# A change to a kernel

A Trainium2 kernel in Tile. Each change is traced through the code before it is run; then its result is given, and at the end why.

## The inputs

From the reference program:

~~~python
D_MODEL = 1024
BATCH = 1
SEQ = 512
DEPTH = 1
GRID_W = 64
CTX_LEN = 256
EPS = 1e-6
MLA_HEADS = 8
MLA_NOPE = 64
MLA_ROPE = 32
MLA_V_HEAD = 64
MLA_Q_LORA = 384
MLA_KV_LORA = 256
MLA_WIDTH = MLA_HEADS * MLA_V_HEAD
MLA_SCALE = (MLA_NOPE + MLA_ROPE) ** -0.5
ROPE_AXIS_DIM = MLA_ROPE // 2
ROPE_THETA = 10000.0
Q_BLOCK = 128
GLA_HEADS = 4
GLA_HEAD_K = 128
GLA_HEAD_V = 128
GLA_KEY = GLA_HEADS * GLA_HEAD_K
GLA_VALUE = GLA_HEADS * GLA_HEAD_V
GLA_QSCALE = GLA_HEAD_K ** -0.5
GATE_RANK = 16
GATE_NORM = 16.0
GLA_CHUNK = 64
D_FF = 2816
CONV_W = 3
IN_SPLITS = (MLA_Q_LORA, MLA_KV_LORA, MLA_ROPE, GLA_KEY, GLA_KEY, GLA_VALUE, GLA_VALUE, 2 * GATE_RANK, 2 * D_MODEL)
IN_COLS = sum(IN_SPLITS)
kernel_name = "hybrid_mla_gla_convglu_dit"
_drawn_inputs = setup_inputs
def setup_inputs(seed: int = 0) -> dict:
    key = jax.random.key(seed)
    ks = jax.random.split(key, 24)
    f32 = jnp.float32
    def normal(k, shape, s=1.0):
        return s * jax.random.normal(k, shape, f32)
    def dense(k, shape, fan_in, gain=1.0):
        return normal(k, shape, gain * fan_in ** -0.5)
    def norm_gain(k, shape):
        return 1.0 + normal(k, shape, 0.05)
    return {
        "x": normal(ks[0], (BATCH, SEQ, D_MODEL)),
        "c": normal(ks[1], (BATCH, D_MODEL)),
        "ctx": normal(ks[2], (BATCH, CTX_LEN, D_MODEL)),
        "c_ctx": normal(ks[3], (D_MODEL,)),
        "w_ada": dense(ks[4], (DEPTH, D_MODEL, 6 * D_MODEL), D_MODEL, 0.5),
        "b_ada": normal(ks[5], (DEPTH, 6 * D_MODEL), 0.01),
        "norm1_g": norm_gain(ks[6], (DEPTH, D_MODEL)),
        "w_in": dense(ks[7], (DEPTH, D_MODEL, IN_COLS), D_MODEL),
        "q_norm_g": norm_gain(ks[8], (DEPTH, MLA_Q_LORA)),
        "w_uq": dense(ks[9], (DEPTH, MLA_Q_LORA, MLA_HEADS * (MLA_NOPE + MLA_ROPE)), MLA_Q_LORA),
        "kv_norm_g": norm_gain(ks[10], (DEPTH, MLA_KV_LORA)),
        "w_ukv": dense(ks[11], (DEPTH, MLA_KV_LORA, MLA_HEADS * (MLA_NOPE + MLA_V_HEAD)), MLA_KV_LORA),
        "gla_w_decay": dense(ks[12], (DEPTH, 2, GATE_RANK, GLA_KEY), GATE_RANK),
        "gla_b_decay": normal(ks[13], (DEPTH, 2, GLA_KEY), 0.1),
        "gla_norm_g": norm_gain(ks[14], (DEPTH, GLA_HEAD_V)),
        "w_br_mla": dense(ks[15], (DEPTH, MLA_WIDTH, D_MODEL), MLA_WIDTH),
        "w_br_gla": dense(ks[16], (DEPTH, GLA_VALUE, D_MODEL), GLA_VALUE),
        "w_out": dense(ks[17], (DEPTH, D_MODEL, D_MODEL), D_MODEL),
        "norm2_g": norm_gain(ks[18], (DEPTH, D_MODEL)),
        "w_up": dense(ks[19], (DEPTH, D_MODEL, 2 * D_FF), D_MODEL),
        "conv_w": dense(ks[20], (DEPTH, CONV_W, CONV_W, D_FF), CONV_W * CONV_W),
        "conv_b": normal(ks[21], (DEPTH, D_FF), 0.01),
        "w_down": dense(ks[22], (DEPTH, D_FF, D_MODEL), D_FF),
        "final_g": norm_gain(ks[23], (D_MODEL,)),
    }
def setup_inputs(seed=0):
    import zlib
    import numpy as np
    out = dict(_drawn_inputs(seed))
    spreads = {}
    factors = {'ctx': 3.775,
     'c_ctx': 3.183,
     'b_ada': 5.415,
     'norm1_g': 4.866,
     'q_norm_g': 8.0,
     'w_uq': 4.111,
     'kv_norm_g': 8.0,
     'gla_w_decay': 3.211,
     'gla_b_decay': 8.0,
     'gla_norm_g': 8.0,
     'norm2_g': 3.533,
     'conv_b': 43.178}
    for name, (base, spread) in spreads.items():
        noise = np.random.default_rng([zlib.crc32(name.encode()), seed]).standard_normal(out[name].shape)
        drawn = base * np.exp(spread * noise) if base else spread * noise
        out[name] = jnp.asarray(drawn.astype(out[name].dtype))
    for name, factor in factors.items():
        out[name] = (out[name] * factor).astype(out[name].dtype)
    return out
~~~

## The kernel

This version passes the check below. Parts that the changes do not touch are left out, as marked.

~~~python
from contextlib import ExitStack
import numpy as np
import concourse.bass as bass
import concourse.tile as tile
from concourse import mybir
from concourse._compat import with_exitstack
F32 = mybir.dt.float32
F32R = mybir.dt.float32r
I32 = mybir.dt.int32
AF = mybir.ActivationFunctionType
ALU = mybir.AluOpType
AX = mybir.AxisListType
T = 512
C = 256
D = 1024
KT = 8
NH = 8
GH = 4
FF = 2816
NF = FF // 128
EPS = 1e-6
ATT_SCALE = 96.0 ** -0.5
GQ_SCALE = 128.0 ** -0.5
CQ, CKV, CKR, CGQ, CGK, CGV, CGR, CLOW, CGA, CGB = (
    0, 384, 640, 672, 1184, 1696, 2208, 2720, 2752, 3776)
ROWS = [("c", 8), ("c_ctx", 8), ("norm1_g", 8), ("b_ada", 48), ("q_norm_g", 3), ("kv_norm_g", 2),
# ... lines 27 to 32 left out
NROWS = _r
NROW1 = ROW0["q_norm_g"]
def _constants():
    k = {}
    i = np.arange(128)
    ident = np.eye(128, dtype=np.float32)
    twice_diag = np.ones((128, 128), np.float32) + ident
    below = ((i[:, None] % 64) < i[None, :64]).astype(np.float32)
    sel = np.zeros((128, 2), np.float32)
# ... lines 42 to 58 left out
NCONST = 128 * 2 + 64 + 2
@with_exitstack
def block_kernel(ctx: ExitStack, tc: tile.TileContext, p, out):
    nc = tc.nc
    V, A, G, PE, SY = nc.vector, nc.scalar, nc.gpsimd, nc.tensor, nc.sync
    cnt = [0]
    def tl(pool, shape, dt, tag, bufs=None):
        cnt[0] += 1
        kw = {} if bufs is None else {"bufs": bufs}
        return pool.tile(shape, dt, name=f"{tag}_{cnt[0]}", tag=tag, **kw)
    cpool = ctx.enter_context(tc.tile_pool(name="cpool", bufs=1))
    small = ctx.enter_context(tc.tile_pool(name="small", bufs=2))
    s4 = ctx.enter_context(tc.tile_pool(name="s4", bufs=30))
    st = ctx.enter_context(tc.tile_pool(name="st", bufs=4))
    psp = ctx.enter_context(tc.tile_pool(name="psp", bufs=4, space=bass.MemoryType.PSUM))
    A.preload_act_table_set("natural_log_exp_and_others")
    def pb():
        return tl(psp, [128, 512], F32, "pb", 4)
    def p2():
        return tl(psp, [128, 1024], F32, "p2", 2)
    def S4(shape, dt=F32R):
        return tl(s4, shape, dt, "s4")
    def S4f():
        return S4([128, 1024], F32)
    def sm(n, tag, bufs=2):
        return tl(small, [128, n], F32, tag, bufs)
    def raw_tile():
        return tl(st, [128, 1024], F32, "raw", 3)
    def whl():
        return tl(st, [128, 1024], F32R, "whi", 4), tl(st, [128, 1024], F32R, "wlo", 4)
    def f(ap):
        return ap.bitcast(F32)
    def tt(eng, out_, a, b, op):
        return eng.tensor_tensor(out=out_, in0=a, in1=b, op=op)
    def sub(eng, out_, a, b):
        eng.tensor_tensor(out=out_, in0=a, in1=b, op=ALU.subtract)
    def split(hi, lo, src, eng=None):
        A.copy(hi, src)
        sub(eng or G, lo, src, f(hi))
    def mm3(o, sh, sl, mh, ml, first, last):
        PE.matmul(o, lhsT=sh, rhs=mh, start=first, stop=False)
        PE.matmul(o, lhsT=sh, rhs=ml, start=False, stop=False)
        PE.matmul(o, lhsT=sl, rhs=mh, start=False, stop=last)
    def mm(o, a, b, first=True, last=True):
        PE.matmul(o, lhsT=a, rhs=b, start=first, stop=last)
    def k3(t_, k, n):
        return t_[:, 0:k * n].rearrange("p (k n) -> p k n", k=k)
    def grp(ap, a):
        return ap.rearrange("p (a b) -> p a b", a=a)
    def rep(ap, a):
        return ap.rearrange("p (a b) -> p a b", a=1).broadcast_to([ap.shape[0], a, ap.shape[1]])
    def each(ap, n):
        return ap.rearrange("p (a b) -> p a b", b=1).broadcast_to([ap.shape[0], ap.shape[1], n])
    def rstd(ss, n, inv_n):
        v, r, t = sm(n, f"rv{n}"), sm(n, f"rr{n}"), sm(n, f"rt{n}")
        V.tensor_scalar(out=v, in0=ss, scalar1=inv_n, scalar2=EPS, op0=ALU.mult, op1=ALU.add)
        V.tensor_scalar(out=r.bitcast(I32), in0=v.bitcast(I32), scalar1=-0.5, scalar2=1597463007.0,
                        op0=ALU.mult, op1=ALU.add)
        V.tensor_scalar(out=v, in0=v, scalar1=-0.5, scalar2=None, op0=ALU.mult)
# ... lines 118 to 123 left out
                tt(V, t, t, v, ALU.mult)
                V.scalar_tensor_tensor(out=r, in0=t, scalar=1.5, in1=r, op0=ALU.add, op1=ALU.mult)
        return r
    def rstd_exp(ss, n, inv_n):
        v, r, t = sm(n, f"rv{n}"), sm(n, f"rr{n}"), sm(n, f"rt{n}")
        V.tensor_scalar(out=v, in0=ss, scalar1=-0.5 * inv_n, scalar2=-0.5 * EPS, op0=ALU.mult, op1=ALU.add)
        A.activation(r, v, AF.Ln, scale=-2.0)
        A.activation(r, r, AF.Exp, scale=-0.5)
        if n == 1:
            V.tensor_scalar(out=t, in0=r, scalar1=r, scalar2=v, op0=ALU.mult, op1=ALU.mult)
            V.tensor_scalar(out=r, in0=t, scalar1=1.5, scalar2=r, op0=ALU.add, op1=ALU.mult)
        else:
            tt(V, t, r, r, ALU.mult)
            tt(V, t, t, v, ALU.mult)
            V.scalar_tensor_tensor(out=r, in0=t, scalar=1.5, in1=r, op0=ALU.add, op1=ALU.mult)
        return r
    def view(name):
        return p[name][0].rearrange("(k p) n -> p k n", p=128)
    w_in, w_ada, w_uq, w_ukv = view("w_in"), view("w_ada"), view("w_uq"), view("w_ukv")
    w_brm, w_brg, w_out, w_up, w_down = (view("w_br_mla"), view("w_br_gla"), view("w_out"), view("w_up"),
                                         view("w_down"))
    def load_cols(w, c0, n=128, k0=0, k1=KT):
        r = raw_tile()
        SY.dma_start(out=k3(r, k1 - k0, n), in_=w[:, k0:k1, c0:c0 + n])
        return r
    def split_w(r, n=1024, eng=None):
        h, l = whl()
        split(h[:, 0:n], l[:, 0:n], r[:, 0:n], eng)
        return h, l
    cst = tl(cpool, [128, NCONST], F32, "cst")
    pcol = tl(cpool, [128, 128], F32, "pcol")
    cwT = tl(cpool, [128, 198], F32, "cwT")
    ident = cst[:, 0:128]
    twice_diag = cst[:, 128:256]
    below = cst[:, 256:320]
    sel = cst[:, 320:322]
    ones = tl(cpool, [128, 128], F32, "ones")
    V.memset(ones, 1.0)
    cstat = tl(cpool, [128, KT, 32], F32, "cstat")
    modsh2 = tl(cpool, [128, 8], F32, "modsh2")
    modsc2 = tl(cpool, [128, 8], F32, "modsc2")
    b1sc = tl(cpool, [128, 8], F32, "b1sc")
    b2sc = tl(cpool, [128, 8], F32, "b2sc")
    def cols(name, j, n):
        return pcol[:, ROW0[name] + j:ROW0[name] + j + n]
    def col(name, j):
        return cols(name, j, 1)
    def mod_part(c0, acc, tile_):
        for k0 in (0, 4):
            r3 = k3(tile_(), 4, 256)
            SY.dma_start(out=r3, in_=w_ada[:, k0:k0 + 4, c0:c0 + 256])
            for k in range(4):
                c_ = cstat[:, k0 + k, 0:1]
                if k0 + k == 0:
                    V.tensor_scalar(out=acc, in0=r3[:, k, :], scalar1=c_, scalar2=None, op0=ALU.mult)
                else:
                    V.scalar_tensor_tensor(out=acc, in0=r3[:, k, :], scalar=c_, in1=acc, op0=ALU.mult, op1=ALU.add)
        return acc
    def mod_small(acc, dst, add_cols, mul_cols):
        ps = pb()
        for i in range(2):
            mm(ps[:, i:i + 1], acc[:, i * 128:(i + 1) * 128], ones[:, 0:1])
        tt(V, dst, ps[:, 0:2], add_cols, ALU.add)
        if mul_cols is not None:
            tt(V, dst, dst, mul_cols, ALU.mult)
    def mod_fin(j, acc):
        j2 = 2 * (j % 4)
        if j < 4:
            mod_small(acc, modsh2[:, j2:j2 + 2], cols("b_ada", 24 + j2, 2), None)
        else:
            mod_small(acc, modsc2[:, j2:j2 + 2], b2sc[:, j2:j2 + 2], cols("norm2_g", j2, 2))
    def mp_tile():
        return sm(256, "mp", 1)
    def mod_norm2(j, tile_):
        return mod_part(3072 + j * 256, mp_tile(), tile_)
    def mod_bcast(acc, dst):
        ps = pb()
        mm(ps[:, 0:256], ones, acc)
        tt(V, dst, dst, ps[:, 0:256], ALU.add)
    hTh = [S4([128, 2, 512]) for _ in range(4)]
    hTl = [S4([128, 2, 512]) for _ in range(4)]
    cTh, cTl = [], []
    def lat(kt, a=0, n=512):
        return hTh[kt // 2][:, kt % 2, a:a + n], hTl[kt // 2][:, kt % 2, a:a + n]
    def cxt(kt, a=0, n=256):
        return cTh[kt // 4][:, kt % 4, a:a + n], cTl[kt // 4][:, kt % 4, a:a + n]
    def tok(kt, t):
        return lat(kt, t * 128, 128) if t < 4 else cxt(kt, (t - 4) * 128, 128)
    def proj(w, ps, tokens=lat, n=512):
        wh, wl = k3(w[0], 8, 128), k3(w[1], 8, 128)
        for k in range(KT):
            h_, l_ = tokens(k)
            mm3(ps[:, 0:n], wh[:, k, :], wl[:, k, :], h_, l_, k == 0, k == 7)
    LF = S4([128, 1024])
    lfs = LF[:, 0:768]
    WD = S4([128, 1024])
    wst, smask = WD[:, 0:512], f(WD)[:, 512:1024]
    oT = [None] * 4
    with tc.tile_pool(name="e1", bufs=1) as e1:
        def EK(n=768, dt=F32):
            return tl(e1, [128, n], dt, "kT", 4)
        def EP():
            return tl(e1, [128, 768], F32, "P", 4)
        qtab = tl(e1, [128, 512], F32, "qtab")
        X0 = tl(e1, [128, 512], F32, "X", 1)
        pk, pk2, pw = X0[:, 0:128], X0[:, 128:256], grp(X0[:, 256:512], 2)
        ktab = tl(e1, [128, 512], F32, "pl", 2)
        V.memset(cstat, 0.0)
        G.memset(f(WD), 0.0)
        def load_rows(eng, name, k):
            src = p[name]
            if name == "c_ctx":
                src = src.rearrange("(a b) -> a b", b=128)
            elif name == "gla_b_decay":
                src = src[0].rearrange("x (a b) -> (x a) b", b=128)
            else:
                src = src.rearrange("x (a b) -> (x a) b", b=128)
            r0 = ROW0[name]
            eng.dma_start(out=pk[r0:r0 + k, :] if r0 < NROW1 else pk2[r0 - NROW1:r0 - NROW1 + k, :], in_=src)
        last = [None]
        def in_turn(out_, in_):
            if last[0] is None:
                last[0] = SY.dma_start(out=out_, in_=in_)
            else:
                with tc.issue_after(last[0].ins):
                    last[0] = SY.dma_start(out=out_, in_=in_)
        def load_ada(j):
            a_, b_ = S4([128, 8, 128], F32), k3(raw_tile(), 8, 128)
            in_turn(a_, w_ada[:, :, j * 128:j * 128 + 128])
            in_turn(b_, w_ada[:, :, 1024 + j * 128:1024 + j * 128 + 128])
            return a_, b_
        kvw = [[S4([128, 4, 256]) for _ in range(2)] for _ in range(2)]
        def load_w(j):
            r = EK()
            in_turn(r[:, 0:640], w_in[:, j, CQ:CQ + 640])
            split(kvw[j // 4][0][:, j % 4, :], kvw[j // 4][1][:, j % 4, :], r[:, 384:640])
            return split_w(r, 384)
        def load_x(t):
            x_t = S4([128, 1024], F32)
            src = p["x"][0, t * 128:(t + 1) * 128, :] if t < 4 else p["ctx"][0, (t - 4) * 128:(t - 3) * 128, :]
            in_turn(x_t, src)
            return x_t
        for i_, (name, k) in enumerate(ROWS):
            load_rows((A if i_ < 4 else G), name, k)
        SY.dma_start(out=cst, in_=p["consts"][:, 0:NCONST])
        xs = [load_x(t) for t in range(2)]
        junk = tl(e1, [128, 1024], mybir.dt.bfloat16, "ph", 2)
        def normalise(t0, n):
            ss = sm(n, f"ssx{n}")
            for t in range(n):
                A.activation(junk, xs[t0 + t], AF.Square, accum_out=ss[:, t:t + 1])
            r_ = rstd_exp(ss, n, 1.0 / D)
            with tc.issue_after(stat.ins):
                for t in range(n):
                    V.tensor_scalar(out=xs[t0 + t], in0=xs[t0 + t], scalar1=r_[:, t:t + 1], scalar2=None, op0=ALU.mult)
        ps0 = pb()
        PE.transpose(ps0[:, 0:16], pk[0:16, :], ident[0:16, 0:16])
        cc = pcol[:, 0:16]
        V.tensor_copy(cc, ps0[:, 0:16])
        se, sc_ = sm(16, "se", 1), sm(16, "sc_", 1)
        A.activation(se, cc, AF.Exp, scale=-1.0)
        V.tensor_scalar(out=se, in0=se, scalar1=1.0, scalar2=None, op0=ALU.add)
        V.reciprocal(sc_, se)
        tt(V, cstat[:, :, 0], cc[:, 0:8], sc_[:, 0:8], ALU.mult)
        stat = tt(V, cstat[:, :, 1], cc[:, 8:16], sc_[:, 8:16], ALU.mult)
        ps0 = pb()
        PE.transpose(ps0[:, 0:NROW1], pk[0:NROW1, :], ident[0:NROW1, 0:NROW1])
        V.tensor_copy(pcol[:, 16:NROW1], ps0[:, 16:NROW1])
        for dst, j in ((b1sc, 8), (b2sc, 32)):
            V.tensor_scalar(out=dst, in0=pcol[:, ROW0["b_ada"] + j:ROW0["b_ada"] + j + 8], scalar1=1.0, scalar2=None,
                            op0=ALU.add)
        shc, scc = tl(small, [128, 8, 2], F32, "shc", 1), tl(small, [128, 8, 2], F32, "scc", 1)
        def modulation(j, ada):
            mp = pb()
            for i in range(2):
                for rnd in range(2):
                    for g in range(4):
                        kt = 2 * g + rnd
                        mm(mp[32 * g:32 * g + 32, 128 * i:128 * i + 128], cstat[:, kt, :], ada[i][:, kt, :], rnd == 0,
                           rnd == 1)
            rows = EP()[:, 0:256]
            V.tensor_copy(rows, mp[:, 0:256])
            mm(mp[:, 256:258], rows[:, 0:128], sel)
            mm(mp[:, 258:260], rows[:, 128:256], sel)
            V.tensor_scalar(out=shc[:, j, :], in0=mp[:, 256:258], scalar1=col("b_ada", j), scalar2=None, op0=ALU.add)
            V.tensor_scalar(out=scc[:, j, :], in0=mp[:, 258:260], scalar1=b1sc[:, j:j + 1], scalar2=col("norm1_g", j),
                            op0=ALU.add, op1=ALU.mult)
        def modulated(j, ctx_, t0=0, n=None):
            n = n or (2 if ctx_ else 4)
            tp = pb()
            for t in range(n):
                PE.transpose(tp[:, t * 128:(t + 1) * 128], xs[4 * ctx_ + t0 + t][:, j * 128:(j + 1) * 128], ident)
            ht = EP()
            A.activation(ht[:, 0:128 * n], tp[:, 0:128 * n], AF.Identity, scale=scc[:, j, ctx_:ctx_ + 1],
                         bias=shc[:, j, ctx_:ctx_ + 1])
            h_, l_ = cxt(j) if ctx_ else lat(j, t0 * 128, n * 128)
            V.tensor_copy(h_, ht[:, 0:128 * n])
            sub(G if ctx_ else V, l_, ht[:, 0:128 * n], f(h_))
        def load_misc():
            r = raw_tile()
            r3 = k3(r, 8, 64)
            SY.dma_start(out=r3[:, :, 0:32], in_=w_in[:, :, CKR:CKR + 32])
            SY.dma_start(out=r3[:, :, 32:64], in_=w_in[:, :, CLOW:CLOW + 32])
            mh, ml_ = S4([128, 8, 128]), S4([128, 8, 128])
            src = k3(raw_tile(), 8, 128)
            V.tensor_copy(src[:, :, 0:32], r3[:, :, 0:32])
            sw_o = src[:, :, 32:64].rearrange("p k (a s d) -> p k a s d", a=2, s=2)
# ... lines 331 to 338 left out
        def decay_weights():
            r = raw_tile()
            for d in range(2):
                SY.dma_start(out=r[64 * d:64 * d + 16, 0:512], in_=p["gla_w_decay"][0, d])
            wd2 = S4([128, 2, 512])
            for d in range(2):
                rw = slice(64 * d, 64 * d + 16)
                split(wd2[rw, 0, :], wd2[rw, 1, :], r[rw, 0:512], V)
            for d in range(2):
                rw = slice(64 * d, 64 * d + 16)
                for n in range(3):
                    SY.dma_start(out=f(wst)[64 * d + 16 * n:64 * d + 16 * n + 16, :], in_=f(wd2)[rw, n % 2, :])
# ... lines 351 to 360 left out
        def kv_w(j, k):
            return [kvw[j // 4][i][:, j % 4, k * 128:(k + 1) * 128] for i in range(2)]
        def latents(j, a, b):
            h_, l_ = lat(j, a, b - a)
            f_, l8 = j == 0 and a == 0, j == 7
            for k in range(2):
                mm3(kb_[k][:, a:b], *kv_w(j, k), h_, l_, f_, l8)
            for k in range(3):
                ws = slice(k * 128, (k + 1) * 128)
                mm3(qb_[k][:, a:b], wj[j][0][:, ws], wj[j][1][:, ws], h_, l_, f_, l8)
# ... lines 371 to 374 left out
        for j in range(8):
# ... lines 376 to 390 left out
            if j == 3:
                normalise(4, 2)
                for _ in range(2):
                    cTh.append(S4([128, 4, 256]))
                    cTl.append(S4([128, 4, 256]))
                decay_weights()
            if j >= 4:
# ... lines 398 to 408 left out
            if j >= 1:
                latents(j, 0, 512)
        def spread(ps, r_, n):
            for t in range(n):
                mm(ps[:, t * 128:(t + 1) * 128], r_[:, t:t + 1].broadcast_to([128, 128]), ident)
        def squares(banks, n):
            sq = [EK() for _ in banks]
            for i, (s_, b_) in enumerate(zip(sq, banks)):
                A.activation(s_[:, 0:128 * n], b_, AF.Square)
                if i:
                    tt(V, sq[0][:, 0:128 * n], sq[0][:, 0:128 * n], s_[:, 0:128 * n], ALU.add)
            return sq[0]
        def factors(sq, n, width):
            ss = pb()
            for t in range(n):
                mm(ss[:, t:t + 1], sq[:, t * 128:(t + 1) * 128], ones[:, 0:1])
            return rstd_exp(ss[:, 0:n], n, 1.0 / width)
        kvLh, kvLl, kvC = S4([128, 2, 512]), S4([128, 2, 512]), S4([128, 4, 256])
        def kvl(k, t=None):
            if t is None:
                return (kvLh[:, k, :], kvLl[:, k, :]), (kvC[:, k, :], kvC[:, 2 + k, :])
            if t < 4:
                return kvLh[:, k, t * 128:(t + 1) * 128], kvLl[:, k, t * 128:(t + 1) * 128]
            a = (t - 4) * 128
            return kvC[:, k, a:a + 128], kvC[:, 2 + k, a:a + 128]
        def kv_norm(banks, rk, n, i):
            rp = pb()
            spread(rp, rk, n)
            rb = EP()
            A.copy(rb[:, 0:128 * n], rp[:, 0:128 * n])
            for k in range(2):
                kn = EP()
                V.scalar_tensor_tensor(out=kn[:, 0:128 * n], in0=banks[k], scalar=col("kv_norm_g", k),
                                       in1=rb[:, 0:128 * n], op0=ALU.mult, op1=ALU.mult)
                split(*kvl(k)[i], kn[:, 0:128 * n], V)
        mps = [None, None]
        def misc(i):
            mps[i] = pb()
            tokens, n = ((lat, 512), (cxt, 256))[i]
            for k in range(KT):
                h_, l_ = tokens(k)
                mm3(mps[i][:, 0:n], mwh[:, k, :], mwl[:, k, :], h_, l_, k == 0, k == 7)
            for d in range(2):
                src = mps[i][64 + 32 * d:96 + 32 * d, 0:n]
                hi = lfs[64 * d:64 * d + 32, 512 * i:512 * i + n]
                A.copy(hi, src)
                sub(V, lfs[64 * d + 32:64 * d + 64, 512 * i:512 * i + n], src, f(hi))
        VV = [S4([128, 1024]) for _ in range(6)]
        wvh, wvl = S4([128, 1024]), S4([128, 1024])
        wkh, wkl = whl()
        for k in range(2):
            r = raw_tile()
            SY.dma_start(out=r, in_=w_ukv[:, k, :])
            r4 = r.rearrange("p (h s d) -> p h s d", h=8, s=2)
            for s, (h_, l_) in ((1, (wvh, wvl)), (0, (wkh, wkl))):
                hv, lv = grp(h_[:, k * 512:(k + 1) * 512], 8), grp(l_[:, k * 512:(k + 1) * 512], 8)
                A.copy(hv, r4[:, :, s, :])
                sub(G, lv, r4[:, :, s, :], f(hv))
        wqh, wql = [], []
        for k in range(3):
            r = raw_tile()
            SY.dma_start(out=r[:, 0:768], in_=w_uq[:, k, :])
            r3 = grp(r[:, 0:768], 8)
            h_, l_ = whl()
            h3, l3 = grp(h_, 8), grp(l_, 8)
            A.copy(h3[:, :, 0:96], r3)
            sub(G, l3[:, :, 0:96], r3, f(h3[:, :, 0:96]))
            for z in (h3, l3):
                src = f(z)[:, :, 64:96].rearrange("p h (a s d) -> p h a s d", a=2, s=2)
                dst = z[:, :, 96:128].rearrange("p h (a s d) -> p h a s d", a=2, s=2)
                for s in range(2):
                    V.tensor_copy(dst[:, :, :, s, :], src[:, :, :, 1 - s, :])
            wqh.append(h3)
            wql.append(l3)
        kps = [None]
        def prep_q(h):
            qp = pb()
            for k in range(3):
                mm3(qp, wqh[k][:, h, :], wql[k][:, h, :], qch[k], qcl[k], k == 0, k == 2)
            X = tl(e1, [128, 512], F32, "X", 1)
            tt(V, X, qp, qtab, ALU.mult)
            q2 = S4([128, 2, 512])
            V.tensor_copy(q2[:, 0, :], X)
            sub(V, q2[:, 1, :], X, f(q2[:, 0, :]))
            return q2
        def prep_k(h):
            i, pr = h % 2, h // 2
            if i == 0:
                kp = p2()
                for (a, b, n) in ((0, 512, 0), (512, 768, 1)):
                    for k in range(2):
                        ws = slice(k * 512 + pr * 128, k * 512 + (pr + 1) * 128)
                        mh, ml = kvl(k)[n]
                        mm3(kp[:, a:b], wkh[:, ws], wkl[:, ws], mh, ml, k == 0, k == 1)
                kps[0] = kp
            A.copy(kTh[i][0:64, :], kps[0][64 * i:64 * i + 64, 0:768])
            sub(V, kTl[i][0:64, :], kps[0][64 * i:64 * i + 64, 0:768], f(kTh[i][0:64, :]))
        def values(t):
            ps = pb()
            for k in range(2):
                sh, sl = kvl(k, t)
                mm3(ps, sh, sl, wvh[:, k * 512:(k + 1) * 512], wvl[:, k * 512:(k + 1) * 512], k == 0, k == 1)
            v4 = VV[t].rearrange("p (r b d) -> p r b d", r=4, b=4)
            p4 = ps.rearrange("p (r i d) -> p r i d", r=4, i=2)
            A.copy(v4[:, :, 0::3, :], p4)
            sub(V, v4[:, :, 1:3, :], p4, f(v4[:, :, 0::3, :]))
# ... lines 515 to 556 left out
        def softmax(h, q2):
            i = h % 2
            P = []
            for n in range(4):
                cs = slice(n * 128, (n + 1) * 128)
                sp = p2()
                for (a, b) in ((0, 512), (512, 768)):
                    mm3(sp[:, a:b], q2[:, 0, cs], q2[:, 1, cs], kTh[i][:, a:b], kTl[i][:, a:b], True, True)
                mx, rs = sm(1, "mx", 4), sm(1, "rs", 4)
                V.tensor_reduce(out=mx, in_=sp[:, 0:768], op=ALU.max, axis=AX.X, negate=True)
                pt = EP()
                A.activation(pt, sp[:, 0:768], AF.Exp, bias=mx, accum_out=rs)
                V.reciprocal(rs, rs)
                G.tensor_scalar(out=pt, in0=pt, scalar1=rs, scalar2=1.0, op0=ALU.mult, op1=ALU.mult)
                P.append(pt)
            return P
        def heads_out(h, po):
            i, pr = h % 2, h // 2
            if i == 0:
                oT[pr] = S4([128, 2, 512])
            rw, ro = slice(64 * i, 64 * i + 64), slice(64 - 64 * i, 128 - 64 * i)
            hi, lo = oT[pr][rw, 0, :], oT[pr][rw, 1, :]
            A.copy(hi, po[rw, :])
            rest = tl(e1, [128, 512], F32, "pl", 2)
            A.copy(rest[rw, :], po[ro, :])
            sub(V, lo, po[rw, :], f(hi))
            tt(G, lo, f(lo), rest[rw, :], ALU.add)
        pend = [None]
        def attend(h, P):
            i, pr = h % 2, h // 2
            po = pb()
            vs = slice(h * 128, (h + 1) * 128)
            for half in range(2):
                for kk in range(3):
                    tp = pb()
                    for m in range(2):
                        for n in range(2):
                            PE.transpose(tp[:, m * 256 + n * 128:m * 256 + (n + 1) * 128],
                                         P[2 * half + n][:, (2 * kk + m) * 128:(2 * kk + m + 1) * 128], ident)
                    ph, pl = tl(e1, [128, 512], F32R, "ph", 2), tl(e1, [128, 512], F32R, "pl", 2)
                    c_ = A.copy(ph, tp)
                    if half == 0 and kk == 1 and pend[0] is not None:
                        with tc.issue_after(c_.ins):
                            heads_out(*pend[0])
                    sub(V, pl, tp, f(ph))
                    for m in range(2):
                        kt = 2 * kk + m
                        for x in (ph, pl):
                            mm(po[:, half * 256:(half + 1) * 256], VV[kt][:, vs], x[:, m * 256:(m + 1) * 256],
                               kt == 0 and x is ph, kt == 5 and x is pl)
                    if (h, half, kk) in between:
                        gla_v(0, between.index((h, half, kk)))
            pend[0] = (h, po)
        glav, wv = [], [None, None]
        between = [(5, 1, 2), (6, 0, 2), (6, 1, 2), (7, 0, 1), (7, 0, 2), (7, 1, 0)]
        def gla_v_weights(half):
            wv[half] = []
            for k0 in (0, 4):
                r = raw_tile()
                SY.dma_start(out=k3(r, 4, 256), in_=w_in[:, k0:k0 + 4, CGV + half * 256:CGV + half * 256 + 256])
                h_, l_ = split_w(r)
                for k in range(4):
                    wv[half].append((k3(h_, 4, 256)[:, k, :], k3(l_, 4, 256)[:, k, :]))
        def gla_v(half, t):
            if half == 0 and t % 2 == 0:
                glav.append(S4([128, 2, 512], F32))
            ps = pb()
            for k in range(KT):
                sh, sl = tok(k, t)
                mm3(ps[:, 0:256], sh, sl, *wv[half][k], k == 0, k == 7)
            A.copy(glav[t // 2][:, t % 2, half * 256:half * 256 + 256], ps[:, 0:256])
        for h in range(NH):
            P = softmax(h, q2s[h])
            if h == 0:
                for t in range(2, 6):
                    values(t)
                q2s.append(prep_q(1))
            if h + 1 < NH:
                prep_k(h + 1)
            if h + 2 < NH:
                q2s.append(prep_q(h + 2))
            if h == 5:
                gla_v_weights(0)
            attend(h, P)
            if h == 6:
                part = mod_norm2(0, raw_tile)
            elif h == 7:
                mod_fin(0, part)
                part = mod_norm2(1, raw_tile)
        heads_out(*pend[0])
        gla_v_weights(1)
        for t in range(6):
            gla_v(1, t)
            if t in (1, 3):
                mod_fin((t + 1) // 2, part)
                part = mod_norm2((t + 3) // 2, raw_tile)
        mod_fin(3, part)
    def sigmoid(dst, ps):
        A.activation(dst, ps, AF.Exp, scale=-1.0)
        A.activation(dst, dst, AF.Ln, bias=1.0)
        A.activation(dst, dst, AF.Exp, scale=-1.0)
    yT = [None] * GH
    m1 = [None] * 4
    gt1 = S4([128, 1024], F32)
    G.dma_start(out=gt1, in_=p["b_ada"][0:1, 2048:3072].broadcast_to([128, 1024]))
    with tc.tile_pool(name="egl", bufs=1) as eg:
        G.memset(smask, 1.0)
        G.memset(grp(smask, 4)[:, :, 0:1], 0.0)
        one_c = ones[:, 0:1].broadcast_to([128, 256])
        def E2(tag, n, bufs):
            return tl(eg, [128, 2, n], F32, tag, bufs)
        def w2():
            return tl(eg, [128, 512], F32, "w2", 2)
        def proj_kq(h):
            wk = split_w(load_cols(w_in, CGK + h * 128))
            kp = p2()
            proj(wk, kp)
            proj(wk, kp[:, 512:768], cxt, 256)
            gk = tl(eg, [128, 768], F32, "gk", 1)
            A.copy(gk, kp[:, 0:768])
            wq = split_w(load_cols(w_in, CGQ + h * 128))
            qp = pb()
            proj(wq, qp)
            gq = tl(eg, [128, 512], F32, "gq", 1)
            A.activation(gq, qp, AF.Copy, scale=GQ_SCALE)
            return gk, gq
        def decay(h):
            zp, zc = p2(), [pb(), pb()]
            T1, T2, C1, C2 = E2("T1", 512, 2), E2("T2", 512, 2), E2("C1", 256, 1), E2("C2", 256, 1)
            for d in range(2):
                rw = slice(64 * d, 64 * d + 64)
                wd = wst[rw, h * 128:(h + 1) * 128]
                mm(zp[:, d * 512:(d + 1) * 512], wd, lfs[rw, 0:512])
                mm(zc[d][:, 0:256], wd, lfs[rw, 512:768])
            z2 = (zp[:, 0:512], zp[:, 512:1024])
            c2 = (zc[0][:, 0:256], zc[1][:, 0:256])
# ... lines 693 to 705 left out
            for d, (mi, la, tot) in enumerate(((63, 127, 255), (64, 0, 0))):
                B4 = grp(T1[:, d, :], 4)
                V.tensor_copy(ml[:, 0, 4 * d:4 * d + 4], B4[:, :, mi])
                V.tensor_copy(ml[:, 1, 4 * d:4 * d + 4], B4[:, :, la])
                sub(V, grp(T2[:, d, :], 4), B4, B4[:, :, mi:mi + 1].broadcast_to([128, 4, 128]))
                V.tensor_scalar(out=C2[:, d, :], in0=C1[:, d, :], scalar1=C1[:, d, tot:tot + 1], scalar2=-1.0,
                                op0=ALU.subtract, op1=ALU.mult)
# ... lines 713 to 718 left out
        def g8(t_):
            return t_.rearrange("p d (a b) -> p (d a) b", a=4)
        def apply(kq, dec):
            gk, gq = kq
            T1, T2, C1, C2, ml = dec
            Qp, Qi = S4([128, 2, 512], F32), S4([128, 2, 512], F32)
            tt(G, C1, rep(gk[:, 512:768], 2), C1, ALU.mult)
            tt(V, Qp, rep(gq, 2), T1, ALU.mult)
            tt(V, T2, rep(gk[:, 0:512], 2), T2, ALU.mult)
            tt(V, g8(T1), g8(T2), each(ml[:, 2, :], 128), ALU.mult)
            tt(V, g8(Qi), g8(Qp), each(ml[:, 0, :], 128), ALU.mult)
            return Qp, Qi
        ORDER = ([0, 1, 2, 3], [3, 2, 1, 0])
        def vh(h, t):
            return glav[t // 2][:, t % 2, h * 128:(h + 1) * 128]
        def to_tokens(dec):
            T1, T2, C1, C2, ml = dec
            tp, tc_ = p2(), pb()
            for d in range(2):
                for t in range(2):
                    PE.transpose(tc_[:, d * 256 + t * 128:d * 256 + (t + 1) * 128], C1[:, d, t * 128:(t + 1) * 128], ident)
            V.tensor_copy(C2, grp(tc_, 2))
            for d in range(2):
                for t in ORDER[d][:3]:
                    PE.transpose(tp[:, d * 512 + t * 128:d * 512 + (t + 1) * 128], T1[:, d, t * 128:(t + 1) * 128], ident)
            A.copy(T1[:, 0, 0:384], tp[:, 0:384])
            A.copy(T1[:, 1, 128:512], tp[:, 640:1024])
        def states(h, dec):
            T1, T2, C1, C2, ml = dec
            up = p2()
            St = tl(eg, [128, 2, 4, 128], F32, "S", 1)
            for d in range(2):
                for t in range(2):
                    mm(up[:, d * 512:d * 512 + 128], C2[:, d, t * 128:(t + 1) * 128], vh(h, 4 + t), t == 0, t == 1)
                for n in range(3):
                    t = ORDER[d][n]
                    mm(up[:, d * 512 + (n + 1) * 128:d * 512 + (n + 2) * 128], T1[:, d, t * 128:(t + 1) * 128], vh(h, t))
            for d in range(2):
                A.copy(St[:, d, ORDER[d][0], :], up[:, d * 512:d * 512 + 128])
            for n in range(3):
                for d in range(2):
                    t, t_ = ORDER[d][n], ORDER[d][n + 1]
                    V.scalar_tensor_tensor(out=St[:, d, t_, :], in0=St[:, d, t, :], scalar=ml[:, 1, 4 * d + t:4 * d + t + 1],
                                           in1=up[:, d * 512 + (n + 1) * 128:d * 512 + (n + 2) * 128],
                                           op0=ALU.mult, op1=ALU.add)
            return St
        def output(h, dec, Q, St):
            K = dec[1]
# ... lines 767 to 769 left out
            for t in range(4):
                c0, c1 = slice(t * 128, t * 128 + 64), slice(t * 128 + 64, t * 128 + 128)
                cs = slice(t * 128, t * 128 + 128)
                mm(xp[:, c0], K[:, 1, cs], Qp[:, 1, c0])
                mm(xp[0:64, c1], K[:, 0, c0], Qp[:, 0, c1])
                mm(xp[64:128, c1], K[:, 1, c1], Qp[:, 1, c1])
                ys = slice(t * 64, t * 64 + 64)
                mm(yp[0:64, ys], K[:, 0, c0], Qp[:, 0, c0])
                mm(yp[64:128, ys], K[:, 0, c1], Qp[:, 0, c1])
            Am = w2()
            tt(V, grp(Am, 4), grp(xp, 4), rep(twice_diag, 4), ALU.mult)
            for hf in range(2):
                rw = slice(64 * hf, 64 * hf + 64)
                V.copy_predicated(grp(Am, 4)[rw, :, rw], below.bitcast(I32).rearrange("p (a b) -> p a b", a=1)[rw]
                                  .broadcast_to([64, 4, 64]), grp(yp[rw, :], 4))
            op = pb()
            for t in range(4):
                cs = slice(t * 128, (t + 1) * 128)
                mm(op[:, cs], Qi[:, 0, cs], St[:, 0, t, :], True, False)
                mm(op[:, cs], Qi[:, 1, cs], St[:, 1, t, :], False, False)
                mm(op[:, cs], Am[:, cs], vh(h, t), False, True)
            on = w2()
            A.activation(on, op, AF.Square)
            so = sm(4, "so")
            V.tensor_reduce(out=so, in_=grp(on, 4), op=ALU.add, axis=AX.X)
            ro = rstd_exp(so, 4, 1.0 / 128)
            tt(V, grp(on, 4), grp(op, 4), each(ro, 128), ALU.mult)
            return on
        def gate(h):
            wr = split_w(load_cols(w_in, CGR + h * 128))
            rp = pb()
            proj(wr, rp)
            gr = tl(eg, [128, 512], F32, "gr", 1)
            sigmoid(gr, rp)
            tt(V, gr, rp, gr, ALU.mult)
            return gr
        def gate_out(h, on, gr):
            tp = pb()
            for t in range(4):
                cs = slice(t * 128, (t + 1) * 128)
                PE.transpose(tp[:, cs], on[:, cs], ident)
            V.scalar_tensor_tensor(out=gr, in0=tp, scalar=col("gla_norm_g", 0), in1=gr, op0=ALU.mult, op1=ALU.mult)
            yT[h] = S4([128, 2, 512])
            split(yT[h][:, 0, :], yT[h][:, 1, :], gr, V)
        def merge_mla(j):
            wga = split_w(load_cols(w_in, CGA + j * 128))
            ga = pb()
            proj(wga, ga)
            sg = tl(eg, [128, 512], F32, "sg", 1)
            sigmoid(sg, ga)
            wbm = split_w(load_cols(w_brm, j * 128, k1=4), 512)
            bm = pb()
            for k in range(4):
                mm3(bm, k3(wbm[0], 4, 128)[:, k, :], k3(wbm[1], 4, 128)[:, k, :], oT[k][:, 0, :], oT[k][:, 1, :], k == 0,
                    k == 3)
            if j % 2 == 0:
                m1[j // 2] = S4([128, 2, 512], F32)
            tt(V, m1[j // 2][:, j % 2, :], bm, sg, ALU.mult)
        dec = decay(0)
        kq = proj_kq(0)
        Q = apply(kq, dec)
        gr = gate(0)
        to_tokens(dec)
        for h in range(GH):
            St = states(h, dec)
            on = output(h, dec, Q, St)
            part = mod_part(2048 + h * 256, mp_tile(), S4f)
            if h + 1 < GH:
                dec = decay(h + 1)
                merge_mla(2 * h)
                kq = proj_kq(h + 1)
            else:
                merge_mla(2 * h)
                merge_mla(2 * h + 1)
            gate_out(h, on, gr)
            if h + 1 < GH:
                Q = apply(kq, dec)
                gr = gate(h + 1)
                to_tokens(dec)
                mod_bcast(part, gt1[:, h * 256:(h + 1) * 256])
                part = mod_norm2(4 + h, S4f)
                merge_mla(2 * h + 1)
                mod_fin(4 + h, part)
    emf = ctx.enter_context(tc.tile_pool(name="emf", bufs=1))
    x2 = [tl(emf, [128, 1024], F32, f"x2{t}") for t in range(4)]
    for t in range(4):
        SY.dma_start(out=x2[t], in_=p["x"][0, t * 128:(t + 1) * 128, :])
    mg = [None] * 8
    wo = []
    def load_wo(k):
        r = raw_tile()
        SY.dma_start(out=r, in_=w_out[:, k, :])
        h_, l_ = S4([128, 1024]), S4([128, 1024])
        split(h_, l_, r, V if k in (5, 7) else G)
        wo.append((h_, l_))
    def up_weights(i):
        return split_w(load_cols(w_up, FF + i * 128)), split_w(load_cols(w_up, i * 128))
    def up_mm(w, ps, a, b):
        for w_, p_ in zip(w, ps):
            wh, wl = k3(w_[0], 8, 128), k3(w_[1], 8, 128)
            for k in range(KT):
                mm3(p_[:, a:b], wh[:, k, :], wl[:, k, :], h2h[k // 2][:, k % 2, a:b], h2l[k // 2][:, k % 2, a:b],
                    k == 0, k == 7)
    with tc.tile_pool(name="emg", bufs=1) as em_:
        def merge_weights(j):
            return (split_w(load_cols(w_in, CGB + j * 128)), split_w(load_cols(w_brg, j * 128, k1=4), 512))
        ahead = merge_weights(0)
        for j in range(8):
# ... lines 878 to 894 left out
            if j == 0:
                mod_bcast(part, gt1[:, 768:1024])
                part = mod_norm2(7, lambda: tl(em_, [128, 1024], F32, "xn", 2))
            elif j == 2:
                mod_fin(7, part)
        for k in range(4, 8):
            load_wo(k)
        h2h = [S4([128, 2, 512]) for _ in range(4)]
        h2l = [S4([128, 2, 512]) for _ in range(4)]
        def w_out_norm(t):
            cs = slice(t * 128, (t + 1) * 128)
            mp = p2()
            for k in range(8):
                for half in range(2):
                    hs = slice(half * 512, (half + 1) * 512)
                    mm3(mp[:, hs], mg[k][:, 0, cs], mg[k][:, 1, cs], wo[k][0][:, hs], wo[k][1][:, hs], k == 0, k == 7)
            xn = tl(em_, [128, 1024], F32, "xn", 2)
            for half in range(2):
                hs = slice(half * 512, (half + 1) * 512)
                tt(V, xn[:, hs], mp[:, hs], gt1[:, hs], ALU.mult)
                tt(V, x2[t][:, hs], x2[t][:, hs], xn[:, hs], ALU.add)
            s2 = sm(1, "s2")
            A.activation(xn, x2[t], AF.Square, accum_out=s2)
            r2 = rstd_exp(s2, 1, 1.0 / D)
# ... lines 919 to 945 left out
        transposed(3, n1)
        w0.append([])
        for c0 in (FF + 256, 256):
            h_, l_ = S4([128, 1024]), S4([128, 1024])
            split(h_, l_, load_cols(w_up, c0))
            w0[2].append((h_, l_))
        z0 = p2()
        ps0.append((z0[:, 0:512], z0[:, 512:1024]))
        up_mm(w0[2], ps0[2], 0, 256)
        for i in range(3):
            up_mm(w0[i], ps0[i], 256, 512)
    with tc.tile_pool(name="eff", bufs=1) as ef:
        fg = tl(ef, [128, 1024], F32, "fg")
        gt2 = tl(ef, [128, 1024], F32, "gt2")
        G.dma_start(out=gt2, in_=p["b_ada"][0:1, 5120:6144].broadcast_to([128, 1024]))
        G.dma_start(out=fg, in_=p["final_g"].rearrange("(a b) -> a b", a=1).broadcast_to([128, 1024]))
        hid, gelu = [], []
        def up_out(i, ps):
            gp, vp = ps
            ac = tl(ef, [128, 512], F32, "ac", 2)
            def cw(dy, dx):
                n = ((dy + 1) * 3 + dx + 1) * NF + i
                return cwT[:, n:n + 1]
# ... lines 969 to 971 left out
            for dy in (-1, 0, 1):
                for dx in (-1, 0, 1):
# ... lines 974 to 977 left out
                    V.scalar_tensor_tensor(out=a3[:, r0:r1, c0:c1], in0=g3[:, r0 + dy:r1 + dy, c0 + dx:c1 + dx],
                                           scalar=cw(dy, dx), in1=a3[:, r0:r1, c0:c1], op0=ALU.mult, op1=ALU.add)
            gelu.append(A.activation(ac, ac, AF.Gelu))
            tt(V, ac, vp, ac, ALU.mult)
            hd = S4([128, 2, 512])
            split(hd[:, 0, :], hd[:, 1, :], ac, V)
            hid.append(hd)
        for i in range(3):
            up_out(i, ps0[i])
        for i in range(3, NF):
            w = up_weights(i)
            if i in (4, 8, 12, 16):
                part = mod_part(5120 + (i - 4) * 64, mp_tile(), raw_tile)
            ps = (pb(), pb())
            up_mm(w, ps, 0, 512)
            up_out(i, ps)
            if i in (5, 9, 13, 17):
                mod_bcast(part, gt2[:, (i - 5) * 64:(i - 1) * 64])
        acc = []
        for t in range(4):
            if t < 2:
                z = p2()
                acc.append([z[:, 0:512], z[:, 512:1024]])
            else:
                acc.append([pb(), pb()])
        def down(k, t, half, w, a=0, n=512):
            cs, hs = slice(t * 128, (t + 1) * 128), slice(half * 512 + a, half * 512 + a + n)
            mm3(acc[t][half][:, a:a + n], hid[k][:, 0, cs], hid[k][:, 1, cs], w[0][:, hs], w[1][:, hs], k == 0,
                k == NF - 1)
        def down_weights(k):
            r = raw_tile()
            SY.dma_start(out=r, in_=w_down[:, k, :])
            return split_w(r)
        NL = 4
# ... lines 1012 to 1014 left out
        for k in range(NF - NL):
            if k in (8, 10, 12, 14):
                r = raw_tile()
                SY.dma_start(out=r, in_=w_down[:, NF - NL + k // 2 - 4, :])
                wl_.append((S4([128, 1024]), S4([128, 1024])))
                split(*wl_[-1], r)
            w = down_weights(k)
            for t in range(4):
                for half in range(2):
                    down(k, t, half, w)
        def residual(eng, t, o_t, a, b, ps):
            tt(V, o_t[:, a:b], ps, gt2[:, a:b], ALU.mult)
            tt(eng, x2[t][:, a:b], x2[t][:, a:b], o_t[:, a:b], ALU.add)
        for t in range(4):
            last = t == 3
            o_t = tl(ef, [128, 1024], F32, "ot", 2)
            parts = [(0, 512), (512, 768), (768, 1024)] if last else [(0, 512), (512, 1024)]
            ss = sm(len(parts), f"ssf{len(parts)}")
            if not last:
                for half in range(2):
                    for n in range(NL):
                        down(NF - NL + n, t, half, wl_[n])
            for i, (a, b) in enumerate(parts):
                if not last:
                    residual(G, t, o_t, a, b, acc[t][i])
                elif i == 0:
                    for n in range(NL):
                        down(NF - NL + n, t, 0, wl_[n])
                    residual(V, t, o_t, a, b, acc[t][0])
                elif i == 1:
                    for n in range(NL):
                        down(NF - NL + n, t, 1, wl_[n], 0, 256)
                    residual(V, t, o_t, a, b, acc[t][1][:, 0:256])
                else:
                    cs = slice(t * 128, (t + 1) * 128)
                    rest = pb()[:, 0:256]
                    for n in range(NL):
                        hd, w = hid[NF - NL + n], wl_[n]
                        mm3(rest, hd[:, 0, cs], hd[:, 1, cs], w[0][:, a:b], w[1][:, a:b], n == 0, n == NL - 1)
                    residual(V, t, o_t, a, b, acc[t][1][:, 256:512])
                    residual(V, t, o_t, a, b, rest)
                A.activation(o_t[:, a:b], x2[t][:, a:b], AF.Square, accum_out=ss[:, i:i + 1])
                if t >= 2:
                    tt(G, x2[t][:, a:b], x2[t][:, a:b], fg[:, a:b], ALU.mult)
            s1 = sm(1, "ssg")
            tt(V, s1, ss[:, 0:1], ss[:, 1:2], ALU.add)
            if last:
# ... lines 1062 to 1073 left out
TC_KW = {"schedule_with_timeline_sim": True}
_INS = ["x", "c", "ctx", "c_ctx", "w_ada", "b_ada", "norm1_g", "w_in", "q_norm_g", "w_uq", "kv_norm_g", "w_ukv",
        "gla_w_decay", "gla_b_decay", "gla_norm_g", "w_br_mla", "w_br_gla", "w_out", "norm2_g", "w_up", "conv_w",
        "conv_b", "w_down", "final_g"]
def kernel(**inputs):
# ... lines 1079 to 1082 left out
    for name in _INS + ["consts"]:
        a = _constants() if name == "consts" else np.ascontiguousarray(inputs[name])
        arrays[f"in_{name}_dram"] = a
        args[name] = nc.dram_tensor(f"in_{name}_dram", a.shape, mybir.dt.from_np(a.dtype), kind="ExternalInput").ap()
    out = nc.dram_tensor("out_0_dram", (1, T, D), F32, kind="ExternalOutput").ap()
# ... lines 1088 to 1092 left out
~~~

## The check

Each version is built for the chip and then run in the instruction-level simulator with its race detector on. The run must end, and the outputs must be finite and agree with the reference within bounds. A version can fail by a data race, a semaphore race, a deadlock, NaN or inf, wrong values, a read of memory that it has not written, or a refusal by the build. The simulator fills memory that was never written with NaN and refuses most reads of bytes that still belong to an earlier tile. Tile gives a tile its slot at its first write; tiles of one tag take their slots in the order in which the code first writes them, while other ready work may be reordered; a deadlock over slots is found when the kernel is built.

## Change 1, to the kernel above

~~~diff
--- before.py
+++ after.py
@@ -157,9 +157,9 @@
     twice_diag = cst[:, 128:256]
     below = cst[:, 256:320]
     sel = cst[:, 320:322]
-    ones = tl(cpool, [128, 128], F32, "ones")
+    ones = tl(cpool, [128, 1], F32, "ones")
     V.memset(ones, 1.0)
-    cstat = tl(cpool, [128, KT, 32], F32, "cstat")
+    csilu = tl(cpool, [128, KT], F32, "csilu")
     modsh2 = tl(cpool, [128, 8], F32, "modsh2")
     modsc2 = tl(cpool, [128, 8], F32, "modsc2")
     b1sc = tl(cpool, [128, 8], F32, "b1sc")
@@ -173,7 +173,7 @@
             r3 = k3(tile_(), 4, 256)
             SY.dma_start(out=r3, in_=w_ada[:, k0:k0 + 4, c0:c0 + 256])
             for k in range(4):
-                c_ = cstat[:, k0 + k, 0:1]
+                c_ = csilu[:, k0 + k:k0 + k + 1]
                 if k0 + k == 0:
                     V.tensor_scalar(out=acc, in0=r3[:, k, :], scalar1=c_, scalar2=None, op0=ALU.mult)
                 else:
@@ -193,12 +193,12 @@
         else:
             mod_small(acc, modsc2[:, j2:j2 + 2], b2sc[:, j2:j2 + 2], cols("norm2_g", j2, 2))
     def mp_tile():
-        return sm(256, "mp", 1)
+        return sm(256, "mp", 2)
     def mod_norm2(j, tile_):
         return mod_part(3072 + j * 256, mp_tile(), tile_)
     def mod_bcast(acc, dst):
         ps = pb()
-        mm(ps[:, 0:256], ones, acc)
+        mm(ps[:, 0:256], ones.broadcast_to([128, 128]), acc)
         tt(V, dst, dst, ps[:, 0:256], ALU.add)
     hTh = [S4([128, 2, 512]) for _ in range(4)]
     hTl = [S4([128, 2, 512]) for _ in range(4)]
@@ -219,6 +219,7 @@
     WD = S4([128, 1024])
     wst, smask = WD[:, 0:512], f(WD)[:, 512:1024]
     oT = [None] * 4
+    cstat = grp(S4f()[:, 0:256], KT)
     with tc.tile_pool(name="e1", bufs=1) as e1:
         def EK(n=768, dt=F32):
             return tl(e1, [128, n], dt, "kT", 4)
@@ -228,7 +229,6 @@
         X0 = tl(e1, [128, 512], F32, "X", 1)
         pk, pk2, pw = X0[:, 0:128], X0[:, 128:256], grp(X0[:, 256:512], 2)
         ktab = tl(e1, [128, 512], F32, "pl", 2)
-        V.memset(cstat, 0.0)
         G.memset(f(WD), 0.0)
         def load_rows(eng, name, k):
             src = p[name]
@@ -284,7 +284,8 @@
         A.activation(se, cc, AF.Exp, scale=-1.0)
         V.tensor_scalar(out=se, in0=se, scalar1=1.0, scalar2=None, op0=ALU.add)
         V.reciprocal(sc_, se)
-        tt(V, cstat[:, :, 0], cc[:, 0:8], sc_[:, 0:8], ALU.mult)
+        tt(V, csilu, cc[:, 0:8], sc_[:, 0:8], ALU.mult)
+        V.tensor_copy(cstat[:, :, 0], csilu)
         stat = tt(V, cstat[:, :, 1], cc[:, 8:16], sc_[:, 8:16], ALU.mult)
         ps0 = pb()
         PE.transpose(ps0[:, 0:NROW1], pk[0:NROW1, :], ident[0:NROW1, 0:NROW1])
@@ -639,18 +640,16 @@
                 gla_v_weights(0)
             attend(h, P)
             if h == 6:
-                part = mod_norm2(0, raw_tile)
+                parts = [mod_norm2(0, S4f)]
             elif h == 7:
-                mod_fin(0, part)
-                part = mod_norm2(1, raw_tile)
+                parts.append(mod_norm2(1, S4f))
         heads_out(*pend[0])
         gla_v_weights(1)
         for t in range(6):
             gla_v(1, t)
             if t in (1, 3):
-                mod_fin((t + 1) // 2, part)
-                part = mod_norm2((t + 3) // 2, raw_tile)
-        mod_fin(3, part)
+                mod_fin(t // 2, parts[t // 2])
+                parts.append(mod_norm2(t // 2 + 2, S4f))
     def sigmoid(dst, ps):
         A.activation(dst, ps, AF.Exp, scale=-1.0)
         A.activation(dst, dst, AF.Ln, bias=1.0)
@@ -829,6 +828,8 @@
         kq = proj_kq(0)
         Q = apply(kq, dec)
         gr = gate(0)
+        mod_fin(2, parts[2])
+        mod_fin(3, parts[3])
         to_tokens(dec)
         for h in range(GH):
             St = states(h, dec)
~~~

### Trace

1. Hunks in order.
 - `ones` shrinks from [128,128] to [128,1]. `cstat` leaves cpool, and `csilu` [128,8] enters cpool.
 - `mod_part` takes its scalar from `csilu[:, k0 + k:k0 + k + 1]`.
 - Tag "mp" goes from 1 to 2 buffers in pool small. `mod_bcast` uses `ones.broadcast_to([128, 128])` as lhsT.
 - `cstat = grp(S4f()[:, 0:256], KT)`, a view of an s4 tile (tag of 30 slots).
 - `V.memset(cstat, 0.0)` is removed. `G.memset(f(WD), 0.0)` stays.
 - The SiLU product goes to `csilu`, then `V.tensor_copy(cstat[:, :, 0], csilu)`. `cstat[:, :, 1]` is written as before.
 - The attention tail keeps a list `parts`, loads w_ada into S4f tiles instead of "raw" ones, and finishes parts 0 and 1 at t = 1 and 3.
 - `mod_fin(2, parts[2])` and `mod_fin(3, parts[3])` are added after `gate(0)`.

2. `ones`. The printed readers are `ones[:, 0:1]` in `mod_small`, in `factors` and in `one_c`, all inside one column. The only full-width reader was `mod_bcast`. The new lhsT has 128 partitions in dim 0 and a step of 0 along the free dimension, count 128. Is that a legal stationary operand? Dim 0 still steps one row, and later dims are element steps along the partition, which the Trainium skill (SBUF page) gives as the form of an operand. `spread` uses the same form, `r_[:, t:t+1].broadcast_to([128, 128])`, as its lhsT. The product is the column sum of acc on every output row, as before. Closed.

3. `csilu`. Written by `tt(V, csilu, cc[:, 0:8], sc_[:, 0:8], ALU.mult)`, [128,8] against [128,8]. The first read is the copy into `cstat[:, :, 0]`, and later ones are in `mod_part`. For k0 = 0, k = 0 the slice is 0:1; for k0 = 4, k = 3 it is 7:8. The values equal the old `cstat[:, k, 0]`. The tile is in cpool, so it lives to the end, when cstat's s4 slot may be gone. Closed.

4. Space. cpool loses 127*4 = 508 bytes for ones and 1024 for cstat, and gains 32 for csilu. small gains 1024 for the second "mp". Before padding that is a net loss of 476 bytes, and s4 keeps its 30 slots. Closed.

5. `cstat` shape. `S4f()` is [128,1024] fp32. The first 256 columns grouped by 8 give [128,8,32], the same shape as before, with element (k, c) at column 32k + c.

6. Who writes all 32 columns of each group before the matmuls read them? The printed writers of the new tile are:
 - `V.tensor_copy(cstat[:, :, 0], csilu)`, columns 0, 32, ..., 224;
 - `stat = tt(V, cstat[:, :, 1], ...)`, columns 1, 33, ..., 225.
 That makes 16 of 256 columns. Formerly the other 240 were zeroed by `V.memset(cstat, 0.0)`. The diff adds no memset under any name, and the remaining `G.memset(f(WD), 0.0)` covers WD's own tile, another slot of the tag.

7. The reader is `modulation`: `mm(mp[32 * g:32 * g + 32, 128 * i:128 * i + 128], cstat[:, kt, :], ada[i][:, kt, :], rnd == 0, rnd == 1)`. First trip i = 0, rnd = 0, g = 0: kt = 0, lhsT is columns 0..31, of which 2..31 were never written. A middle trip, rnd = 0, g = 2: kt = 4, columns 128..159, with 130..159 unwritten. Last trip, rnd = 1, g = 3: kt = 7, columns 224..255, with 226..255 unwritten. So every one of the matmuls reads unwritten bytes.

8. Could the slot hold usable old data? The tiles that precede it in code order of first write are few: WD, two x tiles, and perhaps w_ada or kvw tiles from the left-out lines. Far fewer than 30 seem to precede it, so the slot should be fresh and hold the NaN fill. Were it a reused slot, the bytes would still belong to an earlier tile and the read would be refused. Either way the read is at fault.

9. Does the bad part stay in unused rows? `V.tensor_copy(rows, mp[:, 0:256])` takes all 128 rows, of which only 32g and 32g + 1 are good. Then `mm(mp[:, 256:258], rows[:, 0:128], sel)` contracts over all 128 partitions. `sel` has zeros at unused rows presumably (`_constants` is partly left out), but a NaN times zero is NaN. So if the read of the NaN fill were let through, shc and scc, hence every modulated token, would be NaN. Nothing masks the missing zeros.

10. Can a left-out line fill the gap? From the creation of cstat to the definition of `modulation`, the set-up is printed. Lines 376 to 390 inside the j loop are left out, but they are unchanged, and the earlier code had its zeroing at the removed line. Not guessed further.

11. "mp" slots and `parts`. h = 6 fills parts[0], h = 7 parts[1], using both slots. At t = 1, `mod_fin(0, parts[0])` reads and then parts[2] takes the freed slot. At t = 3, `mod_fin(1, parts[1])`, then parts[3]. After the loop parts 2 and 3 hold both slots until `mod_fin(2, ...)` and `mod_fin(3, ...)`, which precede the next `mp_tile()` in the GLA loop. The indices give j2 = 0, 2, 4, 6 in modsh2, complete. No cycle. Closed.

12. s4 pressure near h = 7: hT 8, cT 4, LF, WD, oT 4, VV 6 make 24; q2 for head 7, up to 3 glav tiles and 2 short-lived w_ada tiles make 30. The w_ada tiles need only a DMA and V reads, so they are released without waiting on later tiles. In the first stage: 8 + 2 + cstat + kvw 4 + 6 x tiles + 4 cT + wd2 + 2 misc is 28, leaving two for w_ada tiles; the exact order is partly left out. No cycle is shown.

13. Weighing. The fault of steps 6 to 9 is met at the first `modulation` matmul, on every schedule. It is a read of never-written SBUF. A slot deadlock is only a remote possibility. The forecast is failure by the read of unwritten memory, with NaN as the next-likeliest way of reporting it.

Verdict before the run: it reads memory that it has not written, or goes out of bounds (chance of passing: 3 in 100).

### Result

The version read memory that it had not written, or went out of bounds.

~~~text
RuntimeError: Attempt to read data for sbuf tensor s4_20_91 (id: 25) accessed memory that's partially uninitialized
~~~

## Trying a fix

Steps 6 and 7 found this fault: `s4_20` is the twentieth tile that `tl` names, the one behind `cstat`, with 16 of its 256 viewed columns written. The removed `V.memset(cstat, 0.0)` set it off. A repair must zero the view before the two column writes; its old place suits.

~~~diff
--- before.py
+++ after.py
@@ -230,4 +230,5 @@
         pk, pk2, pw = X0[:, 0:128], X0[:, 128:256], grp(X0[:, 256:512], 2)
         ktab = tl(e1, [128, 512], F32, "pl", 2)
+        V.memset(cstat, 0.0)
         G.memset(f(WD), 0.0)
         def load_rows(eng, name, k):
~~~

The memset covers all 256 columns that `modulation` reads and stands before both column writes, whose overlap makes them wait for it. It needs no further space, as the s4 tile exists already. The new risk is slight: the slot's first write comes earlier in the code. A slot deadlock in s4, whose count at head 7 comes to 30, or a fault in the left-out lines could still show, but neither seems likely. Chance of passing: 90 in 100.

The patched version passed the check.

The run confirms that the restored zeroing cures the fault and that no second one was hidden behind it, in the simulator; the patched version was not run on a chip. It gives up only the removal of the memset; the move of `cstat` to s4 stays. "must zero the view before the two column writes" is too strict: zeroing only columns 2 to 31 of each group, anywhere before the matmuls, would also do.

## Why change 1 failed

The deciding rule is the checker's, shown by the message: every byte that a plain matmul (not a transpose) reads must have been written, whether or not its value is wanted. The first kernel had the same matmul with all 32 columns of `cstat[:, kt, :]`, protected by the same memset on its cpool tile. That this matmul is the reader is likely; the message names only the tile.

On a chip the stale columns reach only output rows other than 32g and 32g + 1. If `sel` is zero there, finite leftovers would vanish in the `sel` matmuls, while NaN or inf would spread. `_constants` is partly left out and the leftovers are unknown, so harm is unclear (not run).

The trace in hindsight. Steps 6 and 7 decided it, and their column ranges 0..31, 128..159 and 224..255 for kt 0, 4 and 7 recount correctly.

Step 9 is right for the NaN fill; its account of `sel` rested on partly left-out `_constants`. Steps 8 and 12 rested partly on left-out lines for slot order, and step 10 left lines 376 to 390 open. The message settles that no unseen line filled the tile before the read. The slot worry of step 12 is settled by the patched version, which keeps the same tiles and was built and run.

To carry over. When a buffer's memset is dropped, list the columns the remaining writes fill and compare them with the full width each instruction reads, since padding columns that are never wanted are still read.
